# A change to a kernel

A Trainium2 kernel in raw Bass. Each change is traced through the code before it is run; then its result is given, and at the end why.

## The inputs

From the reference program:

~~~python
D_MODEL = 1024
BATCH = 1
SEQ = 512
DEPTH = 1
CHUNK = 64
MIX_WIDTH = D_MODEL
GM_WIDTH = MIX_WIDTH // 2
GM_BLOCK = 128
GM_GROUPS = 4
GM_CH = GM_WIDTH // GM_GROUPS
MLA_HEADS = 8
QK_NOPE = 64
QK_ROPE = 32
QK_DIM = QK_NOPE + QK_ROPE
V_DIM = 64
MLA_WIDTH = MLA_HEADS * V_DIM
Q_LORA = 384
KV_LORA = 256
ROPE_THETA = 10000.0
Q_BLOCK = 128
IN_COLS = 2 * GM_WIDTH + Q_LORA + KV_LORA + QK_ROPE
N_EXPERTS = 64
TOP_K = 8
N_GROUPS = 8
TOPK_GROUPS = 4
EXPERT_FF = 256
SHARED_FF = 256
ROUTED_SCALE = 2.5
EXPERT_BLOCK = 8
EPS = 1e-6
kernel_name = "hybrid_gmlp_mla_moe_adaln_trunk"
_drawn_inputs = setup_inputs
def setup_inputs(seed: int = 0) -> dict:
    key = jax.random.key(seed)
    ks = jax.random.split(key, 32)
    L, D = DEPTH, D_MODEL
    def nrm(k, shape, scale):
        return jax.random.normal(k, shape, dtype=jnp.float32) * scale
    def gain(k, shape):
        return 1.0 + 0.02 * jax.random.normal(k, shape, dtype=jnp.float32)
    offset = jax.random.randint(ks[2], (BATCH, 1), 0, 256, dtype=jnp.int32) * CHUNK
    positions = offset + jnp.arange(SEQ, dtype=jnp.int32)[None, :]
    return {
        "x": nrm(ks[0], (BATCH, SEQ, D), 1.0),
        "c": nrm(ks[1], (BATCH, D), 1.0),
        "positions": positions,
        "norm_mix_g": gain(ks[3], (L, D)),
        "norm_ffn_g": gain(ks[4], (L, D)),
        "w_ada": nrm(ks[5], (L, D, 6 * D), 0.5 * D ** -0.5),
        "b_ada": nrm(ks[6], (L, 6 * D), 0.02),
        "w_in": nrm(ks[7], (L, D, IN_COLS), D ** -0.5),
        "gm_ln_g": gain(ks[8], (L, GM_GROUPS, GM_CH)),
        "gm_ln_b": nrm(ks[9], (L, GM_GROUPS, GM_CH), 0.02),
        "gm_ws": nrm(ks[10], (L, GM_GROUPS, GM_BLOCK, GM_BLOCK), GM_BLOCK ** -0.5),
        "gm_bs": gain(ks[11], (L, GM_GROUPS, GM_BLOCK)),
        "q_a_g": gain(ks[12], (L, Q_LORA)),
        "w_q_up": nrm(ks[13], (L, Q_LORA, MLA_HEADS * QK_DIM), Q_LORA ** -0.5),
        "kv_a_g": gain(ks[14], (L, KV_LORA)),
        "w_kv_up": nrm(ks[15], (L, KV_LORA, MLA_HEADS * (QK_NOPE + V_DIM)), KV_LORA ** -0.5),
        "q_norm_g": gain(ks[16], (L, QK_DIM)),
        "k_norm_g": gain(ks[17], (L, QK_DIM)),
        "out_norm_g": gain(ks[18], (L, MIX_WIDTH)),
        "w_out": nrm(ks[19], (L, MIX_WIDTH, D), MIX_WIDTH ** -0.5),
        "w_router": nrm(ks[20], (L, D, N_EXPERTS), D ** -0.5),
        "router_bias": nrm(ks[21], (L, N_EXPERTS), 0.01),
        "w_exp_gate": nrm(ks[22], (L, N_EXPERTS, D, EXPERT_FF), D ** -0.5),
        "w_exp_up": nrm(ks[23], (L, N_EXPERTS, D, EXPERT_FF), D ** -0.5),
        "w_exp_down": nrm(ks[24], (L, N_EXPERTS, EXPERT_FF, D), EXPERT_FF ** -0.5),
        "w_sh_gate": nrm(ks[25], (L, D, SHARED_FF), D ** -0.5),
        "w_sh_up": nrm(ks[26], (L, D, SHARED_FF), D ** -0.5),
        "w_sh_down": nrm(ks[27], (L, SHARED_FF, D), SHARED_FF ** -0.5),
    }
def setup_inputs(seed=0):
    import zlib
    import numpy as np
    out = dict(_drawn_inputs(seed))
    spreads = {}
    factors = {'norm_mix_g': 4.232,
     'gm_ln_g': 27.906,
     'gm_ln_b': 32.392,
     'gm_bs': 23.117,
     'q_a_g': 8.0,
     'kv_a_g': 4.703,
     'q_norm_g': 5.923,
     'k_norm_g': 8.0,
     'out_norm_g': 3.948,
     'norm_ffn_g': 2.926}
    for name, (base, spread) in spreads.items():
        noise = np.random.default_rng([zlib.crc32(name.encode()), seed]).standard_normal(out[name].shape)
        drawn = base * np.exp(spread * noise) if base else spread * noise
        out[name] = __import__('jax').numpy.asarray(drawn.astype(out[name].dtype))
    for name, factor in factors.items():
        out[name] = (out[name] * factor).astype(out[name].dtype)
    return out
~~~

## The kernel

This version passes the check below. Parts that the changes do not touch are left out, as marked.

~~~python
from contextlib import ExitStack
import numpy as np
import concourse.bass as bass
from concourse import mybir
F32 = mybir.dt.float32
F32R = mybir.dt.float32r
I32 = mybir.dt.int32
ALU = mybir.AluOpType
ACT = mybir.ActivationFunctionType
AX = mybir.AxisListType
P = 128
KB = 1024
# ... lines 13 to 25 left out
def trunk_kernel(nc, a, out):
    S, D = a["x"].shape[1:]
    T = S // P
# ... lines 29 to 42 left out
    NE, _, FF = a["w_exp_gate"].shape[1:]
    FC = FF // P
    EG = NE // N_GROUPS
    BANK = 512
    ADA = a["w_ada"].shape[2] // BANK
# ... lines 48 to 55 left out
    with ExitStack() as ctx:
# ... lines 57 to 59 left out
        def at(name, kb, shape, dt=F32):
            return nc.alloc_sbuf_tensor_at(name, shape, dt, offset=base + int(kb * KB))
        def sem(name):
            return ctx.enter_context(nc.semaphore(name))
        bank = [ctx.enter_context(nc.psum_tensor(f"bank{i}", [P, BANK], F32)) for i in range(8)]
# ... lines 65 to 70 left out
        ada_w = [at(f"ada_w{i}", kb, [P, C, BANK]) for i, kb in enumerate((94, 110, 40))]
# ... lines 72 to 76 left out
        bias0 = [at(f"bias0_{i}", kb, [P, BANK]) for i, kb in enumerate((163, 165, 16))]
# ... lines 78 to 114 left out
        ws_g = at("ws_g", 159, [P, C, FF])
        ws_u = at("ws_u", 167, [P, C, FF])
        ws_d = at("ws_d", 175.5, [P, FC, D])
        sco = at("sco", 151, [P, T, NE])
        bia = at("bia", 152, [P, T, NE])
        rep = at("rep", 153, [P, T, NE])
        m8 = at("m8", 154, [P, T * N_GROUPS, 8])
        cge = at("cge", 32, [P, T, N_GROUPS, N_GROUPS])
        cgt = at("cgt", 33, [P, T, N_GROUPS, N_GROUPS])
        comb = at("comb", 34, [P, T, NE])
        gsum = at("gsum", 130, [P, T, N_GROUPS])
        gmask = at("gmask", 130.25, [P, T, N_GROUPS])
        gneg = at("gneg", 130.5, [P, T, N_GROUPS])
        grank = at("grank", 130.75, [P, T, N_GROUPS])
        v8 = at("v8", 131, [P, T, 8])
        wsum = at("wsum", 131.25, [P, T])
        zero = at("zero", 131.5, [P, 3 * NE])
        flag = at("flag", 132.25, [P, 3 * NE])
        runs = at("runs", 133, [P, 3 * NE])
        lcol = at("lcol", 33.5, [P, 2])
        lmat = at("lmat", 33.75, [P, 2, MAXX])
        ltmp = at("ltmp", 35, [P, 3 * NE])
        eblk = at("eblk", 32, [P, 2, 3, NE])
        HC = C // 2
        w_gu = [[at(f"w_gu{half}_{i}", 40 + 16 * half + 8 * i, [P, 2, HC, FF]) for i in range(2)] for half in range(2)]
        w_d = [at(f"w_d{i}", 72 + 8 * i, [P, FC, D]) for i in range(2)]
        gu_high = [at(f"gu_high{half}", kb, [P, 2, HC, FF], F32R) for half, kb in enumerate((16, 88))]
        gu_low = [at(f"gu_low{half}", kb, [P, 2, HC, FF], F32R) for half, kb in enumerate((24, 102))]
        d_high = at("d_high", 112, [P, FC, D], F32R)
        d_low = at("d_low", 120, [P, FC, D], F32R)
        oute = [at(f"oute{i}", 159 + 4 * i, [P, D]) for i in range(2)]
        pay = at("pay", 96, [P, T, NE, 2])
        selm = at("selm", 100, [P, T, NE])
        posm = at("posm", 101, [P, T, NE])
        onehot = at("onehot", 134, [P, T, P])
# ... lines 150 to 155 stand in the diff
        keys = at("keys", 155, [P, 2, 2, NE])
        left = at("left", 156, [P, 2 * P])
        found = at("found", 157, [P, P])
        found_T = at("found_T", 157.5, [P, P])
        later = at("later", 158, [P, NE])
        wts = at("wts", 110, [P, T, NE])
        flip = at("flip", 111, [P, P])
        src_tab = at("src_tab", 111.5, [P, NE], I32)
        xeT_high = [at("xeT_high0", 151, [P, C, P], F32R)]
        xeT_low = [at("xeT_low0", 155, [P, C, P], F32R)]
        place = [186.0]
        def small(name, shape, dt=F32):
            t = at(name, place[0], shape, dt)
            place[0] += -(-int(np.prod(shape[1:])) // 8) / 32
            assert place[0] <= 207, name
            return t
        ident = small("ident", [P, P])
        ones = small("ones", [P, P])
        tri = small("tri", [P, P])
        gtri = small("gtri", [P, N_GROUPS, N_GROUPS])
        iota = small("iota", [P, P])
        tok = small("tok", [P, T])
        part = small("part", [P, 1])
        backward = small("backward", [P, T])
        epsc = small("epsc", [P, 1])
        freq = small("freq", [P, RH])
        cT = small("cT", [P, C])
        cact = small("cact", [P, C])
        acc = [small(f"ada_acc{i}", [P, BANK]) for i in range(3)]
        ss = small("ss", [P, T])
        lnst = small("lnst", [P, T * GG, 6])
        lnmv = small("lnmv", [P, T * GG, 2])
        latss = small("latss", [P, T, 2])
        qkss = small("qkss", [P, 2, T, H])
        oss = small("oss", [P, T, 2])
        xeT_high.append(at("xeT_high1", place[0], [P, C, P], F32R))
# ... lines 192 to 243 left out
        (sgu_mm, ssilu_ok, shw_ok, shT_tr, shT_ok, sd_mm, sh_ok) = (sem(n) for n in (
            "sgu_mm", "ssilu_ok", "shw_ok", "shT_tr", "shT_ok", "sd_mm", "sh_ok"))
# ... lines 246 to 250 left out
        (d_high_ok, d_low_ok, xe_high_ok, xe_low_ok, hwT_high_ok, hwT_low_ok, gu_mm0, st_y, bias_zero, wup_high_ok, wup_ok, latT_low_ok, wout_high_ok, wout_ok, mixT_high_ok, mixT_low_ok) = (sem(n) for n in (
            "d_high_ok", "d_low_ok", "xe_high_ok", "xe_low_ok", "hwT_high_ok", "hwT_low_ok", "gu_mm0", "st_y", "bias_zero", "wup_high_ok", "wup_ok", "latT_low_ok", "wout_high_ok", "wout_ok", "mixT_high_ok", "mixT_low_ok"))
# ... lines 253 to 256 left out
        def num(E, d=0):
            m, r = E
            return r + d if m is None else m * 4 + (r + d)
        def pairs(E, d=0):
            m, r = E
            return r // 2 + 1 + d if m is None else m * 2 + (r // 2 + 1 + d)
        def fours(E):
            m, r = E
            return r // 4 + 1 if m is None else m + (r // 4 + 1)
        def after(E, d):
            return E[0], E[1] + d
        def exists(E):
            return E[0] is not None or E[1] < NE
        def first(E):
            return E[0] is None and E[1] == 0
        def wait(eng, s, value):
            if not isinstance(value, int) or value > 0:
                eng.wait_ge(s, value)
        apart_sem = {"sp": sem("sp_apart"), "pool": sem("pool_apart")}
        def apart(eng, name):
            eng.sem_inc(apart_sem[name], 1)
        HEAD = 4
        def every_expert(eng, step):
            for r in range(HEAD):
                step((None, r))
            with eng.Fori(0, (NE - 2 * HEAD) // 4) as m:
                for r in range(4):
                    step((m, HEAD + r))
            for r in range(NE - HEAD, NE):
                step((None, r))
        def extra_blocks(eng, step):
            eng.wait_ge(list_ok, 2)
            n = eng.value_load(nextra[0:1, 0:1], min_val=0, max_val=MAXX)
            with eng.If(n > 0):
                with eng.Fori(0, n) as i:
                    step(i)
            return n
        def ada_buffer(j):
# ... lines 295 to 301 stand in the diff
            return ap.rearrange("l n -> (l n)").unsqueeze(0).to_broadcast([P, n])
        lat_cuts = [(n0, min(n0 + BANK, LAT)) for n0 in range(0, LAT, BANK)]
        NL = len(lat_cuts)
        V0 = T * NL
        U0 = V0 + T
        NI = T * H
        EXTRA0 = NE // 2
        HW = HC // 2
        ups = [(w_q_high[:], w_q_low[:], w_q[:])] + [(w_kv_high[c][:], w_kv_low[:, c], w_kv[:, c]) for c in range(KC)]
        SQUARE_AT = {H + 2: (0, 0), H + 3: (1, 0), H + 4: (2, 0), H + 5: (3, 0), 2 * H: (0, 1), 2 * H + 6: (1, 1), 3 * H + 6: (2, 1)}
        LAT_BANK = (2, 3, 4, 6, 7)
        MIXED = ((0, 1), (0, 0), (1, 0), (1, 1), (2, 0), (2, 1), (3, 0), (3, 1))
        MIXED_BANK = (FILL, FILL, FILL, FILL, FILL, 4, 5, 6)
        MIXED_AT = {2 * H + 1 + 2 * n: n for n in range(4)}
        OUT_BANKS = ((0, 1), (2, 7), (4, 5))
        GATE_BANK = (6, 5, 7, FILL)
        block = ctx.enter_context(nc.Block())
        @block.sync
        def _(sp):
            sp.dma_start(cT[:], a["c"].rearrange("b (p c) -> p (b c)", c=C)).then_inc(ld["c"], 16)
            w_in_v = a["w_in"][0].rearrange("(p c) n -> p c n", c=C)
            for n in range(ADA_FIRST):
                s, k0 = divmod(n, 2)
                src = w_ada_v[:, k0 * HK:(k0 + 1) * HK, s * D:(s + 1) * D]
                if n < ADA_FIRST - 1:
                    sp.dma_start(first_w[n][:], src).then_inc(ld_first[n], 16)
                else:
                    for c in range(0, HK, 2):
                        sp.dma_start(first_w[n][:, c:c + 2], src[:, c:c + 2]).then_inc(ld_first[n + c // 2], 16)
                if n == 0:
                    sp.dma_start(x[:], x_dram).then_inc(ld["x"], 16)
            sp.dma_start(w_lat[:], w_in_v[:, :, 2 * GW:]).then_inc(ld["wlat"], 16)
            sp.wait_ge(bias_zero, 1)
            for j in range(ADA_FIRST, ADA):
                i, _ = ada_buffer(j)
                sp.wait_ge(ada_dve, (1, 2, 4)[i] if j < ADA_FIRST + 3 else j - 2)
                sp.dma_start(ada_w[i][:], w_ada_v[:, :, j * BANK:(j + 1) * BANK]).then_inc(ld_ada[i], 16)
                sp.dma_start(bias0[i][0:1, :], a["b_ada"][:, j * BANK:(j + 1) * BANK]).then_inc(ld_ada[i], 16)
# ... lines 340 to 367 left out
            sp.dma_start(ws_d[:], a["w_sh_down"][0].rearrange("(p c) n -> p c n", c=FC)).then_inc(ld["wsd"], 16)
# ... lines 369 to 372 left out
            def load_down(e, i):
                src = a["w_exp_down"][0, bass.ds(e, 1)].rearrange("o (p c) n -> p (o c) n", c=FC)
                for j in range(FC):
                    sp.dma_start(w_d[i][:, j], src[:, j]).then_inc(ld_d[i], 16)
            def down_step(E):
                wait(sp, d_low_ok, num(E, -1))
                apart(sp, "sp")
                load_down(num(E), E[1] % 2)
            def step(E):
                for half in range(2):
                    wait(sp, gu_low_ok[half], num(E, -1))
                    apart(sp, "sp")
                    load_gate_up(num(E), E[1] % 2, half)
                if first(E):
                    for t in range(T):
                        sp.dma_start(out_rows[t * P:(t + 1) * P, :], x[:, t]).then_inc(st_x, 16)
                else:
                    down_step(after(E, -1))
# ... lines 391 to 404 left out
        def _(pool):
# ... lines 406 to 471 left out
            for t in range(T):
                pool.wait_ge(sh_ok, t + 1)
# ... lines 474 to 494 left out
        def _(pe):
# ... lines 496 to 676 left out
            for t in range(T):
                tokens = slice(t % 2 * P, (t % 2 + 1) * P)
                for m in range(2):
                    i = 2 * t + m
                    cols = slice(m * BANK, (m + 1) * BANK)
# ... lines 682 to 690 left out
                        for c4 in range(4):
                            c = half * 4 + c4
                            last = three_passes(bank[OUT_BANKS[i % 3][half]][:], mixT_high[t // 2][:, c, tokens], mixT_low[t // 2][:, c, tokens],
                                                w_out_high[c // 2][:, c % 2, cols], w_out_low[:, c, cols], c4 == 0, c4 == 3)
                    last.then_inc(out_mm, 1)
            def h2_transposes(t):
                pe.wait_ge(h2_ok, t + 1)
                for half in range(2):
                    i = 2 * t + half
                    if i >= 2:
                        pe.wait_ge(h2T_ok, i - 1)
                    for c4 in range(4):
                        last = pe.transpose(bank[4 + i % 2][:, c4 * P:(c4 + 1) * P], h2[:, t, half * 4 + c4::C], ident[:])
                    last.then_inc(h2T_tr, 1)
            pe.wait_ge(ld["wr"], 16)
            pe.wait_ge(x1_ok, 6)
            h2_transposes(0)
            for t in range(T):
                if t + 1 < T:
                    h2_transposes(t + 1)
                pe.wait_ge(h2T_ok, 2 * t + 2)
                for c in range(C):
                    last = pe.matmul(bank[6][:, t * NE:(t + 1) * NE], h2T[:, c, t * P:(t + 1) * P], w_r[:, c, :], start=(c == 0), stop=(c == C - 1))
            last.then_inc(rt_mm, 1)
            def shared_gate(t):
                if t >= 2:
                    pe.wait_ge(shw_ok, t - 1)
                for c in range(C):
                    pe.matmul(bank[4 + t % 2][:, 0:FF], h2T[:, c, t * P:(t + 1) * P], ws_g[:, c, :], start=(c == 0), stop=(c == C - 1))
            def shared_up(t):
                for c in range(C):
                    last = pe.matmul(bank[4 + t % 2][:, FF:2 * FF], h2T[:, c, t * P:(t + 1) * P], ws_u[:, c, :], start=(c == 0), stop=(c == C - 1))
                last.then_inc(sgu_mm, 1)
            def shared_gu(t):
                shared_gate(t)
# ... lines 726 to 743 stand in the diff
                for t in range(T):
                    last = pe.matmul(bank[6][:, 0:2], onehot[:, t, :], pay[:, t, bass.ds(e, 1), :].rearrange("p o c -> p (o c)"), start=(t == 0), stop=(t == T - 1))
                last.then_inc(idx_mm, 1)
            def rows_T(b, loads, n):
                pe.wait_ge(ld_xe[b], loads)
                wait(pe, xe_high_ok, times(n, 2))
                wait(pe, xe_low_ok, times(n, 2))
                for c in range(C):
                    last = pe.transpose(bank[c // 4][:, c % 4 * P:(c % 4 + 1) * P], xe[b][:, c:D:C], ident[:])
                last.then_inc(xeT_tr, 1)
            def gate_up(i, n, before):
                pe.wait_ge(xe_low_ok, times(n, 2) + 2)
                wait(pe, hw_ok, before)
                for half in range(2):
                    pe.wait_ge(gu_low_ok[half], n + 1)
                    for c in range(HC):
                        last = three_passes(bank[2 + i][:], xeT_high[i][:, half * HC + c, :], xeT_low[i][:, half * HC + c, :],
                                            gu_high[half][:, :, c, :], gu_low[half][:, :, c, :], half == 0 and c == 0, half == 1 and c == HC - 1)
                    last.then_inc((gu_mm0, gu_mm)[half], 1)
            def hidden_T(i, n):
                pe.wait_ge(hw_ok, n + 1)
                wait(pe, hwT_low_ok, n)
                for j in range(FC):
                    last = pe.transpose(bank[7][:, j * P:(j + 1) * P], hw[i][:, j::FC], ident[:])
                last.then_inc(hwT_tr, 1)
            def down(n):
                pe.wait_ge(d_low_ok, n + 1)
                pe.wait_ge(hwT_low_ok, n + 1)
                wait(pe, oute_ok, n)
                for m in range(2):
                    cols = slice(m * BANK, (m + 1) * BANK)
                    for j in range(FC):
                        last = three_passes(bank[4 + m][:], hwT_high[:, j, :], hwT_low[:, j, :], d_high[:, j, cols], d_low[:, j, cols], j == 0, j == FC - 1)
                last.then_inc(d_mm, 1)
            def rows_T_of(E):
                rows_T(E[1] % 4, times(fours(E), 16), num(E))
            def gate_up_of(E):
                gate_up(E[1] % 2, num(E), num(E, -1))
            pe.wait_ge(ld["wsh"], 32)
            pe.wait_ge(x1_ok, 2 * T)
            shared_gu(0)
            shared_gate(1)
            pe.wait_ge(key_ok, 1)
            for s in range(2):
                last = pe.transpose(bank[0][:, s * P:(s + 1) * P], keys[:, s].rearrange("p h e -> p (h e)"), ident[:])
            last.then_inc(key_tr, 1)
            shared_up(1)
            pe.wait_ge(sco_ok, 1)
            for t in range(T):
                for t2 in range(t + 1):
                    pe.matmul(bank[6][:, t * NE:(t + 1) * NE], tri[:] if t2 == t else ones[:], selm[:, t2, :], start=(t2 == 0), stop=(t2 == t))
            for t in range(T):
                last = pe.matmul(bank[6][:, T * NE:(T + 1) * NE], ones[:], selm[:, t, :], start=(t == 0), stop=(t == T - 1))
            last.then_inc(pos_mm, 1)
            shared_gu(2)
# ... lines 799 to 831 stand in the diff
                if E[0] is None and E[1] == NE - 2:
                    lists()
            every_expert(pe, step)
            def extra(i):
                e = pe.value_load(list_i[0:1, bass.ds(i, 1)], min_val=0, max_val=NE - 1)
                n = i + NE
                indices(e, i)
                rows_T(0, i * 16 + 16 * (NE // 4 + 1), n)
                gate_up(0, n, n)
                hidden_T(0, n)
                down(n)
            extra_blocks(pe, extra)
        @block.scalar
        def _(act):
            act.dma_start(posi[:], a["positions"].rearrange("b (t p) -> p (b t)", p=P), allow_slow_non_contiguous=True).then_inc(ld["pos"], 16)
            act.dma_start(gmix_col[:], a["norm_mix_g"].rearrange("l (p c) -> p (l c)", c=C)).then_inc(ld["gmix"], 16)
            for s in range(2):
                act.dma_start(b_col[s][:], a["b_ada"][:, s * D:(s + 1) * D].rearrange("l (p c) -> p (l c)", c=C)).then_inc(ld["gmix"], 16)
            act.wait_ge(ld["c"], 16)
            act.activation(cact[:], cT[:], ACT.Silu).then_inc(silu_c, 1)
            def copy_mod(j):
                act.wait_ge(ada_mm, j - ADA_FIRST + 1)
                act.copy(mod[:, j // 2, j % 2 * BANK:(j % 2 + 1) * BANK], bank[j % 2][:]).then_inc(mod_ok, 1)
            act.wait_ge(ld["x"], 16)
            for t in range(T):
                last = act.activation(h[:, t], x[:, t], ACT.Square, accum_out=ss[:, t:t + 1])
            last.then_inc(ss_ok, 1)
            act.wait_ge(ss_ok, 1)
            act.wait_ge(consts, 2)
            act.activation(ss[:], ss[:], ACT.Sqrt, bias=epsc[:], scale=1.0 / D).then_inc(std_ok, 1)
            act.wait_ge(rs_ok, 1)
            def normed(t):
                act.activation(h[:, t], x[:, t], ACT.Copy, scale=ss[:, t:t + 1]).then_inc(h_ok, 1)
            def hT_copy(t):
                for half in range(2):
                    act.wait_ge(hT_tr, 2 * t + half + 1)
                    act.copy(hT[:, half * 4:half * 4 + 4, t * P:(t + 1) * P], bank[4 + (2 * t + half) % 4][:].rearrange("p (c n) -> p c n", c=4)).then_inc(hT_raw, 1)
# ... lines 869 to 895 left out
            for t in range(T):
                for m, (n0, n1) in enumerate(lat_cuts):
                    i = t * NL + m
                    act.wait_ge(proj_mm, i + 1)
                    act.copy(lat[:, t, n0:n1], bank[2 + i % 4][:, 0:n1 - n0]).then_inc(proj_ok, 1)
# ... lines 901 to 915 left out
            for high, _, whole in ups:
                act.copy(high, whole).then_inc(wup_high_ok, 1)
# ... lines 918 to 939 left out
            for t in range(T):
                for m in range(4):
                    i = 4 * t + m
                    act.wait_ge(up_mm, i + 1)
                    if m < 2:
                        act.copy(q[:, t, m * HH:(m + 1) * HH, :], bank[i % 8][:, 0:HH * QD].rearrange("p (h d) -> p h d", h=HH)).then_inc(up_ok, 1)
                    else:
                        src = bank[i % 8][:].rearrange("p (h d) -> p h d", h=HH)
                        act.copy(k[:, t, (m - 2) * HH:(m - 1) * HH, 0:NOPE], src[:, :, 0:NOPE])
                        act.copy(vv[:, t, (m - 2) * HH:(m - 1) * HH, :], src[:, :, NOPE:KVD]).then_inc(up_ok, 1)
# ... lines 950 to 957 left out
            def head_copies(t):
                for j in range(4):
                    half = j % 2
                    act.wait_ge(qkT_tr, 4 * t + j + 1)
                    act.copy((qT, kT)[j // 2][0:QD, half * 4:half * 4 + 4, t * P:(t + 1) * P], bank[j if t == 0 else 4 + j][0:QD, :].rearrange("p (h n) -> p h n", h=4)).then_inc(qkT_ok, 1)
# ... lines 963 to 984 left out
            def mixed_high(n):
                t, half = MIXED[n]
                act.wait_ge(mixT_tr, n + 1)
                act.copy(mixT_high[t // 2][:, half * 4:half * 4 + 4, t % 2 * P:(t % 2 + 1) * P], bank[MIXED_BANK[n]][:].rearrange("p (c n) -> p c n", c=4)).then_inc(mixT_high_ok, 1)
# ... lines 989 to 995 left out
            def prob_copy(i):
# ... lines 997 to 999 left out
                    act.wait_ge(av_mm, i - NPB + 1)
                act.copy(probT[i % NPB][:, 0:(t + 1) * P], bank[FILL + 1 + i % NTB][:, 0:(t + 1) * P]).then_inc(pT_ok, 1)
            exponential(0)
            for i in range(NI):
                if i + 1 < NI:
                    exponential(i + 1)
                prob_copy(i)
                if i in MIXED_AT:
                    mixed_high(MIXED_AT[i])
                if i in SQUARE_AT:
                    square_sum(*SQUARE_AT[i])
            for n in range(4, 2 * T):
                mixed_high(n)
            square_sum(T - 1, 1)
            act.wait_ge(oss_ok, 2 * T)
            act.activation(oss[:], oss[:], ACT.Sqrt, bias=epsc[:], scale=1.0 / GW).then_inc(ostd_ok, 1)
            def std2(t):
                act.wait_ge(ss2_ok, t + 1)
                act.activation(ss[:, t:t + 1], ss[:, t:t + 1], ACT.Sqrt, bias=epsc[:], scale=1.0 / D).then_inc(std2_ok, 1)
            for t in range(T - 1):
                std2(t)
            for t in range(T):
                if t == 1:
                    std2(T - 1)
                for half in range(2):
                    i = 2 * t + half
                    act.wait_ge(h2T_tr, i + 1)
                    act.copy(h2T[:, half * 4:half * 4 + 4, t * P:(t + 1) * P], bank[4 + i % 2][:].rearrange("p (c n) -> p c n", c=4)).then_inc(h2T_ok, 1)
            act.wait_ge(rt_mm, 1)
            act.wait_ge(st_h2, 16 * T)
            act.activation(sco[:], bank[6][:, 0:T * NE].rearrange("p (t e) -> p t e", t=T), ACT.Sigmoid).then_inc(sco_ok, 1)
            def shared_silu(t):
                act.wait_ge(sgu_mm, t + 1)
                if t >= 2:
                    act.wait_ge(shw_ok, t - 1)
# ... lines 1035 to 1043 stand in the diff
                for m in range(2):
                    act.copy(gu_high[half][:, m], w_gu[half][i][:, m]).then_inc(gu_high_ok[half], 1)
            def down_high(i, loads, n):
                act.wait_ge(ld_d[i], loads)
                wait(act, d_mm, n)
                for m in range(2):
                    act.copy(d_high[:, m], w_d[i][:, m]).then_inc(d_high_ok, 1)
            def row_weights(E):
                b = E[1] % 4
                act.wait_ge(ld_xe[b], times(fours(E), 16))
                act.copy(slots[b][:, 1:2], xe[b][:, bass.ds(num(E, D), 1)]).then_inc(w_ok, 1)
            def rows_high(i, n):
                act.wait_ge(xeT_tr, n + 1)
                for m in range(2):
                    act.copy(xeT_high[i][:, m * HC:(m + 1) * HC, :], bank[m][:].rearrange("p (c n) -> p c n", c=HC)).then_inc(xe_high_ok, 1)
            def silu(i, n, free):
                act.wait_ge(gu_mm, n + 1)
                wait(act, hw_ok, free)
                act.activation(sgate[i][:], bank[2 + i][:, 0:FF], ACT.Silu).then_inc(silu_ok, 1)
            def hidden_high(n):
                act.wait_ge(hwT_tr, n + 1)
                wait(act, d_mm, n)
                act.copy(hwT_high[:], bank[7][:, 0:FC * P].rearrange("p (j n) -> p j n", j=FC)).then_inc(hwT_high_ok, 1)
            def gate_up_high_of(half, E):
                gate_up_high(half, E[1] % 2, times(pairs(E), 32), num(E))
            def down_high_of(E):
                down_high(E[1] % 2, times(pairs(E), 16 * FC), num(E))
            def rows_high_of(E):
                if not (E[0] is None and E[1] < 2):
                    act.wait_ge(gu_mm, num(E, -1))
                row_weights(E)
                rows_high(E[1] % 2, num(E))
            def shared_evict(t):
                act.wait_ge(sd_mm, t + 1)
                if t == 0:
                    act.wait_ge(st_x, 16 * T)
                for m in range(2):
                    last = act.copy(x[:, t, m * BANK:(m + 1) * BANK], bank[shared_banks(t)[m]][:])
                last.then_inc(sh_ok, 1)
            act.wait_ge(h2_ok, T)
            shared_silu(0)
            gate_up_high_of(0, (None, 0))
# ... lines 1086 to 1119 stand in the diff
            every_expert(act, step)
            def extra(i):
                n = i + NE
                gate_up_high(0, 0, i * 32 + 32 * (EXTRA0 + 1), n)
                gate_up_high(1, 0, i * 32 + 32 * (EXTRA0 + 1), n)
                down_high(0, i * (16 * FC) + 16 * FC * (EXTRA0 + 1), n)
                rows_high(0, n)
                silu(0, n, n)
                hidden_high(n)
            extra_blocks(act, extra)
        @block.vector
        def _(dve):
            steps = [0]
            def link(ins):
                steps[0] += 1
                ins.then_inc(dve_step, 1)
                dve.wait_ge(dve_step, steps[0])
            def first_block(n):
                s, k0 = divmod(n, 2)
                acc_s, w = (acc_sh1, acc_g1)[s], first_w[n]
                for c in range(HK):
                    kc = k0 * HK + c
                    if n < ADA_FIRST - 1 and c == 0:
                        dve.wait_ge(ld_first[n], 16)
                    elif n == ADA_FIRST - 1 and c % 2 == 0:
                        dve.wait_ge(ld_first[n + c // 2], 16)
                    if kc == 0:
                        ins = dve.tensor_scalar(acc_s[:], w[:, c, :], cact[:, kc:kc + 1], None, ALU.mult)
                    else:
                        ins = dve.scalar_tensor_tensor(acc_s[:], w[:, c, :], cact[:, kc:kc + 1], acc_s[:], ALU.mult, ALU.add)
                    if kc < C - 1:
                        link(ins)
                if k0:
                    ins.then_inc(col_ok, 1)
                    dve.wait_ge(col_ok, s + 1)
# ... lines 1155 to 1309 left out
            def residual(t):
# ... lines 1311 to 1314 left out
                for m in range(2):
                    i = 2 * t + m
                    cols = slice(m * BANK, (m + 1) * BANK)
# ... lines 1318 to 1369 left out
            def shared_hidden(t):
                dve.wait_ge(ssilu_ok, t + 1)
                if t >= 2:
                    dve.wait_ge(shT_tr, t - 1)
                dve.tensor_tensor(hw[t % 2][:], bank[4 + t % 2][:, FF:2 * FF], sgate[t % 2][:], ALU.mult).then_inc(shw_ok, 1)
            def shared_gain():
                dve.wait_ge(ld["wsd"], 16)
                for j in range(FC):
                    last = dve.tensor_tensor(ws_d[:, j], ws_d[:, j], mod[:, GATE2], ALU.mult)
# ... lines 1379 to 1400 left out
            def rows_low(i, n):
                for m in range(2):
                    dve.wait_ge(xe_high_ok, times(n, 2) + (m + 1))
                    lowered(xeT_low[i][:, m * HC:(m + 1) * HC, :], bank[m][:].rearrange("p (c n) -> p c n", c=HC), xeT_high[i][:, m * HC:(m + 1) * HC, :]).then_inc(xe_low_ok, 1)
# ... lines 1405 to 1408 left out
            def hidden_low(n):
                wait(dve, d_mm, n)
                dve.wait_ge(hwT_high_ok, n + 1)
                lowered(hwT_low[:], bank[7][:, 0:FC * P].rearrange("p (j n) -> p j n", j=FC), hwT_high[:]).then_inc(hwT_low_ok, 1)
            def out_copy(i, n, stores):
                dve.wait_ge(d_mm, n + 1)
                wait(dve, st_y, stores)
                for m in range(2):
                    cols = slice(m * BANK, (m + 1) * BANK)
                    last = dve.tensor_tensor(oute[i][:, cols], bank[4 + m][:], mod[:, GATE2, cols], ALU.mult)
                last.then_inc(oute_ok, 1)
            def gate_up_low_of(half, E):
                gate_up_low(half, E[1] % 2, num(E))
            def rows_low_of(E):
                if not (E[0] is None and E[1] < 2):
                    dve.wait_ge(gu_mm, num(E, -1))
                rows_low(E[1] % 2, num(E))
            dve.wait_ge(key_tr, 1)
            for r in range(P // 8):
                best = found[:, 8 * r:8 * r + 8]
                now = bank[0][:, 0:2 * P] if r == 0 else left[:]
                ins = dve.max(best, now)
                if r == P // 8 - 1:
                    ins.then_inc(found_ok, 1)
                    break
                link(ins)
                link(dve.match_replace(left[:], best, now, 0.0))
                if r == 3:
                    shared_hidden(0)
                if r == 7:
                    shared_hidden(1)
            shared_gain()
            dve.wait_ge(found_tr, 1)
            dve.tensor_copy(found_T[:], bank[1][:, 0:P]).then_inc(foundT_ok, 1)
            dve.wait_ge(flip_mm, 1)
            dve.wait_ge(foundT_ok, 1)
            link(dve.scalar_tensor_tensor(later[:], found_T[:, 0:NE], 0.0, bank[1][:, P:P + NE], ALU.is_equal, ALU.mult))
            link(dve.tensor_tensor(later[:], later[:], found_T[:, 0:NE], ALU.add))
            dve.tensor_scalar(src_tab[:], later[:], -1.0, LAST, ALU.mult, ALU.add).then_inc(src_ok, 1)
            gate_up_low_of(0, (None, 0))
            shared_hidden(2)
# ... lines 1450 to 1463 stand in the diff
                dve.tensor_copy(cnt[:], bank[6][:, T * NE:(T + 1) * NE])
                link(dve.scalar_tensor_tensor(posm[:], pos, 1.0, selm[:], ALU.add, ALU.mult))
                dve.tensor_copy(pay[:, :, :, 1], wts[:])
                dve.tensor_scalar(pay[:, :, :, 0], tok[:].unsqueeze(2).to_broadcast([P, T, NE]), -BIG, None, ALU.add)
                dve.tensor_scalar(posm[:], posm[:], -1.0, None, ALU.add)
                link(dve.memset(zero[:], 0.0))
                dve.wait_ge(pool_step, 1)
                for b in range(3):
                    last = dve.tensor_scalar(flag[:, b * NE:(b + 1) * NE], cnt[:], float((b + 1) * P) + 0.5, None, ALU.is_gt)
                link(last)
                link(dve.tensor_tensor_scan(runs[:], flag[:], zero[:], 0.0, ALU.add, ALU.add))
                dve.tensor_copy(nextra[:], runs[:, 3 * NE - 1:3 * NE]).then_inc(list_ok, 1)
                dve.wait_ge(list_ok, 1)
                link(dve.tensor_scalar(runs[:], runs[:], part[:], 1.0, ALU.subtract, ALU.is_equal))
                link(dve.tensor_tensor(flag[:], flag[:], runs[:], ALU.mult))
                for s in range(2):
                    link(dve.tensor_tensor_reduce(ltmp[:], flag[:], eblk[:, s].rearrange("p b e -> p (b e)"), 1.0, 0.0, ALU.mult, ALU.add, lcol[:, s:s + 1]))
                for s in range(2):
                    last = dve.tensor_scalar(lmat[0:MAXX, s, :], ident[0:MAXX, 0:MAXX], lcol[0:MAXX, s:s + 1], None, ALU.mult)
                last.then_inc(lmat_ok, 1)
                dve.wait_ge(lmat_ok, 1)
            def block_lists():
                dve.wait_ge(list_mm, 1)
                dve.tensor_copy(list_i[:], bank[6][:, 0:2 * MAXX])
                dve.tensor_copy(list_f[:], bank[6][:, 0:2 * MAXX]).then_inc(list_ok, 1)
            def step(E):
                E1, E2 = after(E, 1), after(E, 2)
# ... lines 1491 to 1497 stand in the diff
                if E[0] is None and E[1] == NE - 2:
# ... lines 1499 to 1505 stand in the diff
                    down_low(E1[1] % 2, num(E1))
            every_expert(dve, step)
            def extra(i):
                e = dve.value_load(list_i[0:1, bass.ds(i, 1)], min_val=0, max_val=NE - 1)
                n = i + NE
                dve.wait_ge(st_y, i * 16 + 16 * NE)
                dve.tensor_scalar(posx[:], posm[:, :, bass.ds(e, 1)].rearrange("p t o -> p (t o)"), list_f[:, bass.ds(i + MAXX, 1)], None, ALU.subtract).then_inc(posx_ok, 1)
                dve.wait_ge(posx_ok, i + 1)
                one_hot(posx[:].unsqueeze(2))
                index_rows(i)
                gate_up_low(0, 0, n)
                gate_up_low(1, 0, n)
                down_low(0, n)
                rows_low(0, n)
                hidden(0, 0, n)
                hidden_low(n)
                out_copy(0, n, i * 16 + 16 * NE)
            extra_blocks(dve, extra)
def times(n, by):
    return n * by
def kernel(**inputs):
    import concourse.bacc as bacc
    from concourse.bass_utils import run_bass_kernel_spmd
    nc = bacc.Bacc("TRN2", target_bir_lowering=False, num_devices=1)
    arrays = {f"in_{name}": np.ascontiguousarray(v) for name, v in inputs.items()}
    aps = {name: nc.dram_tensor(f"in_{name}", inputs[name].shape, mybir.dt.from_np(arrays[f"in_{name}"].dtype), kind="ExternalInput").ap() for name in inputs}
    out = nc.dram_tensor("out", inputs["x"].shape, F32, kind="ExternalOutput").ap()
    trunk_kernel(nc, aps, out)
    r = run_bass_kernel_spmd(nc, [arrays], core_ids=[0])
    return r.results[0]["out"]
~~~

## The check

Each version is built for the chip and then run in the instruction-level simulator with its race detector on. The run must end, and the outputs must be finite and agree with the reference within bounds. A version can fail by a data race, a semaphore race, a deadlock, NaN or inf, wrong values, a read of memory that it has not written, or a refusal by the build. The simulator fills memory that was never written with NaN and refuses most reads of bytes that still belong to an earlier tile. The race detector takes semaphore waits and drains, with what follows from them, as order. Queue order serves between TensorE's matmuls and transposes, except in the row-tile case below; on another engine it does not order a compute instruction's write after an earlier compute instruction's read, whatever the distance. It also counts as data races, when nothing orders them, two engines on one PSUM bank and 32-partition quadrant, reads included; two matmuls from different row tiles of one tiling mode into one bank and quadrant; and two Pool instructions in which different Q7 cores both read or both write the same 16 partitions, the cores being counted from each operand's start partition. A wait on an engine's compute instruction covers its earlier compute instructions. Most reads of SBUF or PSUM bytes last written under another tensor's name are refused, padding included.

## Change 1, to the kernel above

~~~diff
--- before.py
+++ after.py
@@ -150,6 +150,7 @@
         sgate = [at(f"sgate{i}", 136 + i, [P, FF]) for i in range(2)]
         hw = [at(f"hw{i}", 138 + i, [P, FF]) for i in range(2)]
         hwT = at("hwT", 140, [P, FC, P])
+        sh_hwT = [hwT, at("hwT_other", 128, [P, FC, P])]
         hwT_high = at("hwT_high", 183, [P, FC, P], F32R)
         hwT_low = at("hwT_low", 184, [P, FC, P], F32R)
         xe = [at(f"xe{i}", kb, [P, D + NE]) for i, kb in enumerate((141.75, 146, 167, 171.25))]
@@ -295,7 +296,7 @@
             n = j - ADA_FIRST
             return n % 3, 32 * (n // 3 + 1) + 16
         def shared_banks(t):
-            return ((3, 2), (3, 2), (4, 5), (4, 5))[t]
+            return ((3, 2), (4, 5), (4, 5), (0, 1))[t]
         x_dram = a["x"].rearrange("b (t p) d -> p (b t) d", p=P)
         w_ada_v = a["w_ada"][0].rearrange("(p c) n -> p c n", c=C)
         def bcast(ap, n):
@@ -726,18 +727,23 @@
                 shared_up(t)
             def shared_hT(t):
                 pe.wait_ge(shw_ok, t + 1)
+                if t:
+                    pe.wait_ge(shT_ok, t)
                 for j in range(FC):
                     last = pe.transpose(bank[7][:, j * P:(j + 1) * P], hw[t % 2][:, j::FC], ident[:])
                 last.then_inc(shT_tr, 1)
             def shared_down(t):
                 pe.wait_ge(shT_ok, t + 1)
+                if t == 1:
+                    pe.wait_ge(shw_ok, T)
                 if t == 2:
-                    pe.wait_ge(shw_ok, T)
-                if t in (1, 3):
-                    pe.wait_ge(sh_ok, t)
+                    pe.wait_ge(sh_ok, 2)
+                if t == 3:
+                    pe.wait_ge(xe_high_ok, 4)
+                    pe.wait_ge(xe_low_ok, 4)
                 for m in range(2):
                     for j in range(FC):
-                        last = pe.matmul(bank[shared_banks(t)[m]][:], hwT[:, j, :], ws_d[:, j, m * BANK:(m + 1) * BANK], start=(j == 0), stop=(j == FC - 1))
+                        last = pe.matmul(bank[shared_banks(t)[m]][:], sh_hwT[t % 2][:, j, :], ws_d[:, j, m * BANK:(m + 1) * BANK], start=(j == 0), stop=(j == FC - 1))
                 last.then_inc(sd_mm, 1)
             def indices(e, n):
                 pe.wait_ge(oh_ok, n + 1)
@@ -799,33 +805,36 @@
             shared_gate(3)
             pe.wait_ge(found_ok, 1)
             pe.transpose(bank[1][:, 0:P], found[:], ident[:]).then_inc(found_tr, 1)
+            shared_hT(0)
             pe.wait_ge(foundT_ok, 1)
             pe.wait_ge(flip_set, 1)
             pe.matmul(bank[1][:, P:P + NE], flip[:], found_T[:, NE:2 * NE], start=True, stop=True).then_inc(flip_mm, 1)
+            shared_hT(1)
             shared_up(3)
-            shared_hT(0)
             pe.wait_ge(gains_ok, 3)
             shared_down(0)
+            shared_hT(2)
             pe.wait_ge(src_ok, 1)
             rows_T_of((None, 0))
-            shared_hT(1)
             shared_down(1)
-            shared_hT(2)
+            pe.wait_ge(sh_ok, 1)
+            gate_up_of((None, 0))
             rows_T_of((None, 1))
-            pe.wait_ge(sh_ok, 2)
-            gate_up_of((None, 0))
+            shared_hT(3)
             shared_down(2)
-            shared_hT(3)
+            pe.wait_ge(shT_ok, T)
+            hidden_T(0, 0)
+            shared_down(3)
             gate_up_of((None, 1))
-            shared_down(3)
             pe.wait_ge(sh_ok, T)
             def lists():
                 pe.wait_ge(lmat_ok, 1)
                 pe.matmul(bank[6][:, 0:2 * MAXX], ones[0:MAXX, :], lmat[0:MAXX], start=True, stop=True).then_inc(list_mm, 1)
             def step(E):
-                hidden_T(E[1] % 2, num(E))
-                if exists(after(E, 1)) and not first(E):
-                    gate_up_of(after(E, 1))
+                if not first(E):
+                    hidden_T(E[1] % 2, num(E))
+                    if exists(after(E, 1)):
+                        gate_up_of(after(E, 1))
                 if exists(after(E, 2)):
                     rows_T_of(after(E, 2))
                 down(num(E))
@@ -1035,9 +1044,9 @@
                 act.activation(sgate[t % 2][:], bank[4 + t % 2][:, 0:FF], ACT.Silu).then_inc(ssilu_ok, 1)
             def shared_hT_copy(t):
                 act.wait_ge(shT_tr, t + 1)
-                if t:
-                    act.wait_ge(sd_mm, t)
-                act.copy(hwT[:], bank[7][:, 0:FC * P].rearrange("p (j n) -> p j n", j=FC)).then_inc(shT_ok, 1)
+                if t >= 2:
+                    act.wait_ge(sd_mm, t - 1)
+                act.copy(sh_hwT[t % 2][:], bank[7][:, 0:FC * P].rearrange("p (j n) -> p j n", j=FC)).then_inc(shT_ok, 1)
             def gate_up_high(half, i, loads, n):
                 act.wait_ge(ld_gu[half][i], loads)
                 wait(act, (gu_mm0, gu_mm)[half], n)
@@ -1086,34 +1095,34 @@
             gate_up_high_of(1, (None, 0))
             shared_silu(1)
             shared_silu(2)
+            shared_hT_copy(0)
+            shared_hT_copy(1)
             shared_silu(3)
-            shared_hT_copy(0)
-            shared_evict(0)
+            shared_hT_copy(2)
             act.wait_ge(src_ok, 1)
             rows_high_of((None, 0))
-            shared_hT_copy(1)
+            shared_evict(0)
             shared_evict(1)
-            shared_hT_copy(2)
+            gate_up_high_of(0, (None, 1))
+            silu(0, 0, 0)
             rows_high_of((None, 1))
-            gate_up_high_of(0, (None, 1))
+            shared_hT_copy(3)
             gate_up_high_of(1, (None, 1))
-            silu(0, 0, 0)
+            down_high_of((None, 0))
             shared_evict(2)
-            shared_hT_copy(3)
-            down_high_of((None, 0))
+            hidden_high(0)
             shared_evict(3)
-            gate_up_high_of(0, (None, 2))
-            gate_up_high_of(1, (None, 2))
             def step(E):
                 E1, E2 = after(E, 1), after(E, 2)
-                hidden_high(num(E))
-                if exists(E2) and not first(E):
+                if not first(E):
+                    hidden_high(num(E))
+                if exists(E2):
                     gate_up_high_of(0, E2)
                 if exists(E1):
                     silu(E1[1] % 2, num(E1), num(E1, -1))
                 if exists(E2):
                     rows_high_of(E2)
-                if exists(E2) and not first(E):
+                if exists(E2):
                     gate_up_high_of(1, E2)
                 if exists(E1):
                     down_high_of(E1)
@@ -1450,14 +1459,13 @@
             gate_up_low_of(1, (None, 0))
             shared_hidden(3)
             rows_low_of((None, 0))
-            rows_low_of((None, 1))
             gate_up_low_of(0, (None, 1))
-            gate_up_low_of(1, (None, 1))
             dve.wait_ge(shT_tr, 3)
             hidden(0, 0, 0)
+            rows_low_of((None, 1))
+            gate_up_low_of(1, (None, 1))
             down_low(0, 0)
-            gate_up_low_of(0, (None, 2))
-            gate_up_low_of(1, (None, 2))
+            dve.wait_ge(shT_tr, T)
             def slot_lists():
                 dve.wait_ge(pos_mm, 1)
                 pos = bank[6][:, 0:T * NE].rearrange("p (t e) -> p t e", t=T)
@@ -1491,7 +1499,7 @@
                 hidden_low(num(E))
                 if E[0] is None and E[1] == NE - 1:
                     block_lists()
-                if exists(E2) and not first(E):
+                if exists(E2):
                     gate_up_low_of(0, E2)
                 if exists(E1):
                     hidden(E1[1] % 4, E1[1] % 2, num(E1))
@@ -1499,7 +1507,7 @@
                     slot_lists()
                 if exists(E2):
                     rows_low_of(E2)
-                if exists(E2) and not first(E):
+                if exists(E2):
                     gate_up_low_of(1, E2)
                 out_copy(E[1] % 2, num(E), times(num(E, -1), 16))
                 if exists(E1):
~~~

### Trace

1. Hunks in order.
 - Allocation: `hwT_other` at 128, [P,2,128] fp32, 1 KiB, paired with `hwT` (140) as `sh_hwT`.
 - `shared_banks`: t=1 moves to (4,5), t=3 to (0,1).
 - PE helpers: `shared_hT` gains `shT_ok >= t`; `shared_down` waits change to shw_ok 4 (t=1), sh_ok 2 (t=2), xe_high_ok/xe_low_ok 4 (t=3).
 - PE prologue is reordered, `hidden_T(0, 0)` leaves the first step, and waits sh_ok 1 and shT_ok T are added.
 - ACT: `shared_hT_copy` waits sd_mm t-1 from t=2; the prologue is reordered; `hidden_high(0)` moves ahead of the loop, expert 2's gate/up copies into it.
 - DVE: expert 1's rows go behind `hidden(0,0,0)`; `shT_tr >= T` is added; expert 2's low parts enter the loop.

2. Does `hwT_other` overlap a live tensor? `d_low` covers 120 to 128 (2*1024*4 = 8 KiB), and `gsum` starts at 130. The new tile is 128 to 129, free among printed tensors. The left-out allocations could hold an earlier phase's tensor there; nothing printed shows one still needed. Its first write is `shared_hT_copy(1)`, its first read `shared_down(1)`, behind `shT_ok >= 2`. The writer and name agree.

3. Bank 7 and the two hT buffers. PE hT(0) waits shw_ok 1. hT(1) waits shT_ok 1, so ACT has read bank 7. hT(2) waits 2 and hT(3) waits 3. `hidden_T(0,0)` follows `shT_ok >= T`, so copy 3 is done. Copies: t=0 writes hwT; t=1 writes other; t=2 waits sd_mm 1, so down(0) has read hwT; t=3 waits sd_mm 2, so down(1) has read other. All four are ordered.

4. Banks 4 and 5. shared_down(1) overwrites gate/up results of tokens 2 and 3. Its `shw_ok >= 4` means DVE has read both banks' up halves, and each `shared_hidden` waited ssilu_ok, so ACT's gate reads are covered too. down(2) reuses 4,5 after `sh_ok >= 2`, incremented after evict(1). The loop's `down(0)` follows `sh_ok >= T`, covering evict(2).

5. Banks 2 and 3. shared_down(0) fills 3,2. gate_up of expert 0 writes bank 2 after `pe.wait_ge(sh_ok, 1)`, an increment on ACT's last copy that covers its earlier one. gate_up of expert 1 writes bank 3 under the same cover. Expert 2 needs hw_ok 1 before rewriting bank 2, which `hidden(0,0,0)` supplies.

6. Banks 0 and 1. rows_T(0) follows `src_ok >= 1`, after DVE's last read of the found transpose and flip product. rows_T(1) requires xe_high_ok and xe_low_ok 2. shared_down(3) requires both at 4, so expert 1's two readers have finished. rows_T(2) is issued in step 0, after sh_ok 4 and hence evict(3). No unordered pair remains.

7. Could the prologue lock up? PE up to found_tr needs shw_ok 2; DVE supplies those at r=3 and r=7, with ACT silus 0 and 1 ready. ACT then runs silu(2), copy 0 and copy 1. PE hT(1) needs shT_ok 1 and the flip matmul before it; DVE's found_T copy needs found_tr, already incremented. Copy 1 completes; up(3) gives sgu_mm 4, then silu(3). DVE hidden(2) waits shT_tr 1, hidden(3) waits shT_tr 2; both have arrived.

8. Continuing: PE down(0) gives sd_mm 1, hT(2) gives shT_tr 3, ACT copy 2 gives shT_ok 3. rows_T(0) gives xeT_tr 1. ACT rows_high(0) gives xe_high_ok 2; DVE rows_low(0) gives xe_low_ok 2. PE down(1) gives sd_mm 2. ACT evicts 0 and 1 give sh_ok 2; st_x 64 comes from SP's first step, not dependent on these. PE gate_up(0) gives gu_mm0 1 and gu_mm 1.

9. ACT `gate_up_high_of(0,(None,1))` waits gu_mm0 1, and silu(0,0,0) waits gu_mm 1: both available. DVE has gate_up_low(0, expert 1), then shT_tr 3, then hidden(0): its inputs silu_ok 1 and w_ok 1 come from earlier ACT calls. PE rows_T(1) gives xeT_tr 2; ACT rows_high(1) gives xe_high_ok 4, DVE rows_low(1) gives xe_low_ok 4. PE hT(3) gives shT_tr 4, ACT copy 3 gives shT_ok 4. PE down(2) gives sd_mm 3.

10. PE hidden_T(0,0) needs hw_ok 1 and gives hwT_tr 1. down(3) gives sd_mm 4. gate_up(1) needs gu_low_ok[1] 2: ACT's high half waits gu_mm 1 and a load SP issued without waiting; DVE follows. ACT down_high(0), evict(2), hidden_high(0), evict(3) then all proceed, and sh_ok reaches 4. No cycle.

11. Pool gathers are left out. Does placing ACT rows_high(0) ahead of evict(0) create a Pool cycle? It would need the first gather behind a sh_ok wait. The old order needed rows 0 and 1 before sd_mm 3, so gathers could not follow the whole `sh_ok` loop; a gather interleaved behind sh_ok 1 cannot be excluded from printed lines, but none is shown.

12. SBUF reuse of hw and sgate. Expert 0's hidden writes hw[0] after `shT_tr >= 3`, so hT(2) has read it. Expert 1's hidden writes hw[1] after DVE `shT_tr >= T`, covering hT(3). silu(0) overwrites sgate[0] after gu_mm 1; PE issued that behind down(1)'s shw_ok 4, so hidden(2) has read it. sgate[1] is covered likewise by gu_mm 2. Queue order is not relied on across engines.

13. xeT_high0 at 151 to 155 and xeT_low0 at 155 to 159 overwrite routing scratch; ACT's `src_ok` wait precedes the high write, and DVE is behind xe_high_ok. gu_high[0] for expert 1 is written after gu_mm0 1, and PE had waited gu_low_ok 1, so DVE's read of the old value is finished.

14. First loop trips. E=0: ACT gate_up_high(0, 2) waits gu_mm0 2, issued before PE's sh_ok wait. DVE hidden_low(0) follows hidden_high(0), giving hwT_low_ok 1. PE does rows_T(2), then down(0) with d_low_ok 1. ACT silu(1), rows_high(2), high half 1 and down_high(1) wait gu_mm 2, xeT_tr 3, gu_mm 2 and d_mm 1. E=1: PE hidden_T(1) waits hw_ok 2 and hwT_low_ok 1; gate_up(2) waits xe_low_ok 6 and gu_low_ok 3, all from DVE's step 0.

15. Middle trip E=20: PE transposes hidden 20, gates 21, transposes rows 22, downs 20; ACT prepares 22, silus 21. Last E=63: `exists` drops 64 and 65, leaving hidden and down. Counts: gate_up for 0 and 1 in the prologue, 2 to 63 in steps 1 to 62, 64 in all. ACT gate/up highs: 0, 1 in the prologue, 2 to 63 in steps 0 to 61. hidden_high and hidden_T: one plus 63. The extra blocks' n = i + 64 still fits.

16. PE accumulation groups: no transpose falls between a start and stop in the same bank; hT goes to bank 7 and up(3) to bank 5. The Trainium skill's PSUM page says a start clears bits over the whole bank and quadrants, and gate(3) is complete before up(3) starts, so nothing is lost.

17. The riskiest new access is shared_down(3) in banks 0,1, closed by the `xe_high_ok`/`xe_low_ok` waits at 4 and, afterwards, `sh_ok >= T`. Residual doubt is the hidden tenant of 128 to 129 and the Pool gather order. No failure follows from printed lines, so the forecast is a pass.

Verdict before the run: it passes the check (chance of passing: 84 in 100).

### Result

The version read memory that it had not written, or went out of bounds.

~~~text
RuntimeError: Attempt to read data for sbuf tensor ws_d_136 (id: 94) accessed memory that's potentially conflicting with
  - hwT_high_181 (line 61, 
~~~

## Trying a fix

The message names a refused read of `ws_d`; the bytes belong to `hwT_high`, and the rest of the text is cut. `ws_d` starts at 175.5 and holds 2 * 1024 fp32 values, 8 KiB, so it ends at 183.5. `hwT_high` covers 183 to 184. They share columns 896 to 1023 of `ws_d[:, 1]`, which every `shared_down` reads with m = 1, j = 1. The change puts `hidden_T(0, 0)` before `shared_down(3)` and `hidden_high(0)` before `shared_evict(3)`, so `hwT_tr` 1 lets ACT overwrite that tail before the last read. The write can wait for `sd_mm` 4. `shared_evict(3)` already waits for it, so exchanging the two ACT lines suffices and PE keeps its new order. `hwT_low`, from 184, misses `ws_d`; `hidden_low(0)` needs no change.

~~~diff
--- before.py
+++ after.py
@@ -1111,6 +1111,6 @@
             down_high_of((None, 0))
             shared_evict(2)
+            shared_evict(3)
             hidden_high(0)
-            shared_evict(3)
             def step(E):
                 E1, E2 = after(E, 1), after(E, 2)
~~~

`shared_evict(3)` makes ACT wait for `sd_mm` 4, so every read of `ws_d` is complete before `hwT_high` is written. PE reaches `shared_down(3)` without needing `hwT_high_ok`, and bank 7 stays untouched until `hwT_low_ok` 1, so no cycle arises and no count changes. Remaining risk lies in faults the early stop hid, such as a left-out tenant or a later race in the reordered loop. Chance of passing: 85 in 100.

The patched version passed the check.

The run confirms that holding `hidden_high(0)` behind `shared_evict(3)` removes the refusal; the patched version was not run on a chip. The patch cures the fault by ordering the write after the last read. It gives up the overlap of `hidden_high(0)` with `shared_down(3)`, and the rest of the change stays. Issuing `shared_down(3)` before `hidden_T(0, 0)` on PE would supply the same order, but no run tested that.

## Why change 1 failed

Two tensors at fixed offsets may share bytes only if an order puts the new owner's first write of each shared byte after the old owner's last read of it. The rule of ownership is the check's. Before the change, `hidden_T(0)` stood behind `pe.wait_ge(sh_ok, T)`, which follows all four shared downs.

By the code, a chip is exposed too: both tensors use the same physical bytes and no wait orders the write after the read. Timing there is not run.

The trace in hindsight. Step 10 wrote the fatal order itself: "PE hidden_T(0,0) needs hw_ok 1 and gives hwT_tr 1. down(3) gives sd_mm 4", with `hidden_high(0)` before evict(3). It asked only whether the waits could cycle, not where `hidden_high` writes.

Step 12, on SBUF reuse, covered `hw` and `sgate`; step 13 covered `xeT_high0`, `xeT_low0` and `gu_high[0]`. Neither visited `hwT_high`. Step 2 compared addresses only for the new `hwT_other`, which left the unchanged allocations of `hwT_high` and `ws_d` unexamined although the order of their uses had moved.

Step 17 was therefore wrong to say that no failure follows from printed lines: both allocations and both orders are printed.

To carry over. When a reordering moves a write of a tensor at a fixed address ahead of a wait that it used to follow, compare its byte range with that of every tensor whose accesses that wait had kept before the write, allocations the diff leaves alone included.
